# A change to a kernel

A Trainium2 kernel in raw Bass. Each change is traced through the code before it is run; then its result is given, and at the end why.

## The inputs

From the reference program:

~~~python
D_MODEL = 1024
BATCH = 1
SEQ = 256
DEPTH = 1
MEM_LEN = 256
HEAD_DIM = 64
LRU_WIDTH = D_MODEL // 2
LRU_BLOCKS = 8
LRU_BLOCK_W = LRU_WIDTH // LRU_BLOCKS
CONV_W = 4
LRU_C = 8.0
MOBA_HEADS = 4
MOBA_WIDTH = MOBA_HEADS * HEAD_DIM
MOBA_BLOCK = 256
MOBA_TOPK = 3
Q_CHUNK = 128
MEM_HEADS = 4
MEM_WIDTH = MEM_HEADS * HEAD_DIM
MIX_WIDTH = LRU_WIDTH + MOBA_WIDTH + MEM_WIDTH
IN_WIDTH = 2 * LRU_WIDTH + 3 * MOBA_WIDTH + MEM_WIDTH
D_FF = ((8 * D_MODEL // 3 + 127) // 128) * 128
NORM_EPS = 1e-6
DEPTH_2 = 2
CONV_DIM = 512
CONV_WIDTH = 3
NSA_HEADS = 8
NSA_GROUPS = 2
HEADS_PER_GROUP = NSA_HEADS // NSA_GROUPS
ROT_DIM = HEAD_DIM // 4
ROPE_THETA = 500000.0
CMP_BLOCK = 32
CMP_STRIDE = 16
CMP_HIDDEN = 256
SLC_BLOCK = 64
N_SELECT = 16
WINDOW = 512
MEM_HEAD_DIM = 128
D_FF_2 = 2816
Q_BLOCK = 128
EPS = 1e-6
NEG = -1e30
BIG = 1e30
MIX_IN = 3 * CONV_DIM + NSA_HEADS * HEAD_DIM + 6 * NSA_GROUPS * HEAD_DIM + 3 * NSA_HEADS + MEM_HEADS * MEM_HEAD_DIM + 3 * D_MODEL
def setup_inputs(seed=0):
    out = dict(first_inputs(seed))
    for name, value in second_inputs(seed + 1).items():
        if name != "x":
            out[name + "_2"] = value
    return out
def setup_inputs(seed=0):
    import zlib
    import numpy as np
    out = dict(_drawn_inputs(seed))
    spreads = {}
    factors = {'ffn1_norm': 3.093,
     'mix_norm': 3.153,
     'mem_norm': 8.0,
     'lru_a_b': 55.08,
     'lru_x_b': 46.236,
     'moba_q_norm': 8.0,
     'moba_k_norm': 8.0,
     'mem_q_norm': 8.0,
     'mem_k_norm': 8.0,
     'ffn2_norm': 10.843,
     'mem_norm_2': 39.869,
     'cmp_pos_k_2': 64.0,
     'cmp_k_b1_2': 200.0,
     'cmp_v_b1_2': 200.0,
     'lru_conv_b': 4.967,
     'ffn1_norm_pre_2': 38.467,
     'ffn1_norm_post_2': 55.275,
     'mix_norm_post_2': 30.786,
     'cmp_pos_v_2': 8.0,
     'cmp_k_w1_2': 8.0,
     'cmp_k_w2_2': 8.0,
     'cmp_v_w1_2': 8.0,
     'cmp_v_w2_2': 8.0,
     'w_branch_nsa_2': 6.361,
     'ffn2_norm_pre_2': 44.349,
     'ffn2_norm_post_2': 64.0,
     'conv_w_2': 4.635,
     'w_branch_conv_2': 4.719}
    for name, (base, spread) in spreads.items():
        noise = np.random.default_rng([zlib.crc32(name.encode()), seed]).standard_normal(out[name].shape)
        drawn = base * np.exp(spread * noise) if base else spread * noise
        out[name] = __import__('jax').numpy.asarray(drawn.astype(out[name].dtype))
    for name, factor in factors.items():
        out[name] = (out[name] * factor).astype(out[name].dtype)
    return out
~~~

## The kernel

This version passes the check below. Parts that the changes do not touch are left out, as marked.

~~~python
from contextlib import ExitStack
import numpy as np
import concourse.bass as bass
from concourse import mybir
F32 = mybir.dt.float32
F32R = mybir.dt.float32r
I32 = mybir.dt.int32
ALU = mybir.AluOpType
ACT = mybir.ActivationFunctionType
AX_X = mybir.AxisListType.X
P = 128
T = 256
TT = T // P
D = 1024
KD = D // P
# ... lines 16 to 22 left out
HD = 64
MEM_HD = 128
LRU_TILES = 4
# ... lines 26 to 29 left out
N_CMP = T // CMP_STRIDE - 1
CMP_HIDDEN = 256
CMP_PAIRS = CMP_BLOCK // 2
GROUPS = 2
NSA_HEADS = 8
GATES = 3 * NSA_HEADS
ROT = 8
ROPE_THETA = 500000.0
UNIT = 2048
RING = 3
# ... lines 40 to 44 left out
B1_LRU_X, B1_QK, B1_VC, B1_LRU_G, B1_OUT = B1_MEM + 2, B1_MEM + 4, B1_MEM + 6, B1_MEM + 8, B1_MEM + 10
# ... lines 46 to 49 left out
L_CONV = L_MEM + 4
L_KV, L_Q, L_KVS, L_QMEM, L_STEPS = L_CONV + 6, L_CONV + 7, L_CONV + 9, L_CONV + 11, L_CONV + 13
L_MERGE = [L_STEPS + k for k in (0, 3, 6, 7)] + [L_STEPS + k for k in range(8, 16)]
L_CMP = (L_STEPS + 1, L_STEPS + 4)
# ... lines 54 to 56 left out
L_UNITS = L_FFN2 + FFN_UNITS
assert B1_UNITS % RING == 0 and L_UNITS % RING == 0
# ... lines 59 to 74 stand in the diff
             4: (("kcvc", 0),)}
HEADS = {"q": 0, "k": 1, "mem_q": 2, "mem_k": 3}
FIRST_NSA = 4
CONV_STEP = 6
CONV_FREE = 8
def merge_part(n):
    h, b = divmod(n - FIRST_NSA, 3)
    cuts = (0, 6, 11, 2 * KD)
    return (4 + h, cuts[b], cuts[b + 1]) if n >= FIRST_NSA else None
# ... lines 84 to 86 left out
    at = 0
# ... lines 88 to 95 left out
CONST = {}
CONST_N = columns(CONST, [("ident", P), ("causal", 384), ("zero", 1), ("cmp_mask", TT * 16),
                          ("cmp_valid", TT), ("inv_freq", ROT)])
ALIBI_N = 4 * 384
class Section:
    def __init__(self, layer=None):
        self.layer = layer
    def at(self, first, per_layer, k):
        return k if self.layer is None else self.layer * per_layer + (first + k)
    def unit(self, n):
        return self.at(B1_UNITS, L_UNITS, n)
    def landed(self, n):
        return self.at(16 * B1_UNITS // RING, 16 * L_UNITS // RING, 16 * (n // RING + 1))
    def small(self, f):
        return self.at(S1_SMALL, S_SMALL, f)
    def fill(self, f):
        return self.at(F1_FILLS, F_FILLS, f)
# ... lines 113 to 115 left out
class Steps:
    def __init__(self, eng, sem, first, per_layer):
        self.eng, self.sem, self.totals = eng, sem, (first, per_layer)
    def enter(self, sec):
        self.sec, self.n = sec, 0
    def mark(self, ins):
        ins.then_inc(self.sem, 1)
        self.n += 1
        return self.sec.at(*self.totals, self.n)
    def after(self, value):
        self.eng.wait_ge(self.sem, value)
    def link(self, ins):
        self.after(self.mark(ins))
# ... lines 129 to 132 left out
    def __init__(self, q, k, v, bias, scale, keys, causal, m, row, tile, first, last, factor=None):
        self.q, self.k, self.v, self.bias, self.scale = q, k, v, bias, scale
        self.keys, self.causal, self.m, self.row = keys, causal, m, row
        self.tile, self.first, self.last, self.factor = tile, first, last, factor
# ... lines 137 to 149 left out
def build(nc, stream, b1_params, l_params, pre_in, post_in, x_in, mem1_in, mem2_in, pos_in, const_in, alibi_in, out):
    with ExitStack() as ctx:
# ... lines 152 to 161 left out
        raw = new("raw", [P, RING, UNIT])
        hi = new("hi", [P, RING, UNIT], F32R)
        lo = new("lo", [P, RING, UNIT], F32R)
# ... lines 165 to 168 left out
        rot = place("rot", [P, TT, 16, HD], r_scaled)
# ... lines 170 to 176 left out
        lru_y = place("lru_y", [P, LRU_TILES, T], r_memk)
# ... lines 178 to 183 left out
        lru_xb = place("lru_xb", [P, LRU_TILES, T], r_big + 4160)
        lru_r = place("lru_r", [P, LRU_TILES, T], r_big + 4160 + 4096)
        lru_i = place("lru_i", [P, LRU_TILES, T], r_big + 4160 + 2 * 4096)
        lru_m = place("lru_m", [P, LRU_TILES, T], r_big)
        lru_a = place("lru_a", [P, LRU_TILES, T], r_big + 4160 + 3 * 4096)
# ... lines 189 to 191 left out
        merge = place("merge", [P, 3 * KD * T], r_big)
# ... lines 193 to 209 left out
        qT = place("qT", [P, 4, T], r_qT)
        lru_g = place("lru_g", [P, LRU_TILES, T], r_qT)
# ... lines 212 to 218 left out
        qmemT = new("qmemT", [P, 4, T])
# ... lines 220 to 229 left out
        q_sb = place("q_sb", [P, TT, 512], r_pT)
        hT_last = [place(f"hT_last_{part}", [P, 2, T], r_pT + 2048 * n, F32R) for n, part in enumerate(("hi", "lo"))]
        const = new("const", [P, CONST_N])
# ... lines 233 to 243 left out
        trig = new("trig", [P, 2, TT, ROT])
# ... lines 245 to 248 left out
        neg_half = new("neg_half", [P, 32])
# ... lines 250 to 261 left out
        ident = cst("ident")
# ... lines 263 to 267 left out
        work = psum("work")
        def sem(name):
# ... lines 270 to 276 stand in the diff
        xhi_ready, xlo_ready = sem("xhi_ready"), sem("xlo_ready")
        pre_loaded, post_loaded = sem("pre_loaded"), sem("post_loaded")
        silu_ready, h_ready = sem("silu_ready"), sem("h_ready")
        hThi_ready, hTlo_ready = sem("hThi_ready"), sem("hTlo_ready")
        sum0_ready, sum1_ready = sem("sum0_ready"), sem("sum1_ready")
        ysq_ready, x_ready = sem("ysq_ready"), sem("x_ready")
        small_ready, evac_done = sem("small_ready"), sem("evac_done")
        qk_ready, scored, exp_ready, p_ready = sem("qk_ready"), sem("scored"), sem("exp_ready"), sem("p_ready")
        pT_ready, pT_copied = sem("pT_ready"), sem("pT_copied")
        tile_ready, tile_hi, tile_lo = sem("tile_ready"), sem("tile_hi"), sem("tile_lo")
        trig_asked, trig_ready = sem("trig_asked"), sem("trig_ready")
        dve_step, pool_step = sem("dve_step"), sem("pool_step")
        heads_ready, lam_asked, lam_exp, lam_ready = (sem("heads_ready"), sem("lam_asked"), sem("lam_exp"),
                                                      sem("lam_ready"))
        xb_ready, lru_a_ready, m2_ready, mult_ready, lruy_ready, lruhi_ready = (
            sem("xb_ready"), sem("lru_a_ready"), sem("m2_ready"), sem("mult_ready"), sem("lruy_ready"),
            sem("lruhi_ready"))
        lrulo_ready, gelu_ready = sem("lrulo_ready"), sem("gelu_ready")
        gwhi_ready, gwlo_ready = sem("gwhi_ready"), sem("gwlo_ready")
        hi_piece = sem("hi_piece")
        conv_ready, convhi_ready, convlo_ready = sem("conv_ready"), sem("convhi_ready"), sem("convlo_ready")
        rot_ready, cmpx_ready, cmphi_ready, cmplo_ready = (sem("rot_ready"), sem("cmpx_ready"),
                                                           sem("cmphi_ready"), sem("cmplo_ready"))
        br_half, gate_ready = sem("br_half"), sem("gate_ready")
        br_read, merged_ready = sem("br_read"), sem("merged_ready")
        mhi_ready, mlo_ready = sem("mhi_ready"), sem("mlo_ready")
        stored = sem("stored")
        block = ctx.enter_context(nc.Block())
# ... lines 305 to 310 stand in the diff
                    return headT[HD * (h % 2):HD * (h % 2) + HD, 2 * kind + h // 2, :]
                made = []
# ... lines 313 to 332 left out
            for h in range(NSA_HEADS):
                g, pair, row = h // (NSA_HEADS // GROUPS), h // 2, HD * (h % 2)
# ... lines 335 to 384 left out
        def _(sp):
# ... lines 386 to 414 left out
        def _(pool):
# ... lines 416 to 457 left out
        def _(act):
            def split_high(sec, n, trip=0):
                s = n % RING
# ... lines 461 to 475 stand in the diff
            def load_post(sec, r):
                act.dma_start(post, post_in[bass.ds(sec.layer * 3 + r, 1)].to_broadcast([P, D])).then_inc(post_loaded, 16)
# ... lines 478 to 484 left out
            def x_high(sec, k):
                for i in range(TT):
                    for b in range(2):
                        act.wait_ge(xT_ready, sec.at(16, 16, 4 * k + 2 * i + b + 1))
                        nc.scalar.activation(rows_operand(xT_hi, i, b), rows_bank(i, b), ACT.Copy).then_inc(xhi_ready, 1)
# ... lines 490 to 540 left out
            def by_unit(sec, f, n, trip=0):
                act.wait_ge(unit_used, sec.unit(n + 1) + trip * RING)
                return work[:, f % 3, :]
            def by_small(sec, f, k):
                act.wait_ge(small_ready, sec.small(k + 1))
                return work[:, f % 3, :]
            def copy_out(bank, dst, func=ACT.Copy):
                nc.scalar.activation(dst, bank, func).then_inc(evac_done, 1)
            def pair(tile, w):
                return tile[:, 2 * w:2 * w + 2, :].rearrange("p c t -> p (c t)")
# ... lines 551 to 556 left out
            def copy_pT(sec, n, job):
                act.wait_ge(pT_ready, sec.at(*JOBS, n + 1))
                r, w = job.rows(0), job.pt_width()
                nc.scalar.activation(probT[0:r, n % 2, 0:w], acc[0:r, 2, 0:w], ACT.Copy).then_inc(pT_copied, 1)
            def high_tile(sec, job):
                if job.tile_done:
# ... lines 563 to 574 stand in the diff
                    x_half_squares(i, c)
            split_high(sec, B1_FFN1)
# ... lines 577 to 579 left out
            def mem_squares(sec):
                act.wait_ge(mem_loaded, sec.at(16, 16, 16))
                for i in range(TT):
                    nc.scalar.activation(xs[:, i, :], mem_in[:, i, :], ACT.Square, accum_out=sums[:, i:i + 1]).then_inc(sq_ready, 1)
# ... lines 584 to 595 left out
            for w in range(2):
                bank = by_unit(sec, F1_LRU_X + w, B1_LRU_X + w)
                nc.scalar.activation(lru_in[:, 2 * w:2 * w + 2, CONV_W - 1:], bank.rearrange("p (c t) -> p c t", c=2),
                                     ACT.Copy).then_inc(evac_done, 1)
# ... lines 600 to 605 left out
            for i in range(TT):
                bank = by_unit(sec, F1_VC + i, B1_VC + 1)
# ... lines 608 to 614 stand in the diff
                for c in range(2):
                    ct = 2 * (w % 2) + c
                    ins = nc.scalar.activation(dst[:, ct, :], bank[:, T * c:T * c + T], ACT.Sigmoid, bias=bias[:, ct:ct + 1])
                ins.then_inc(evac_done, 1)
            def head_out(name):
                kind = HEADS[name]
                nc.scalar.activation(pair(headT, kind), by_small(sec, F1_HEADS[name], S1_HEADS[name]), ACT.Copy,
                                     scale=b1p("g_heads")[:, kind:kind + 1]).then_inc(evac_done, 1)
# ... lines 623 to 625 left out
            act.wait_ge(evac_done, F1_GATE + 2)
            jobs = jobs_of(sec)
            exps(sec, 0, jobs[0])
            for n, job in enumerate(jobs):
                if n + 1 < len(jobs):
                    exps(sec, n + 1, jobs[n + 1])
                if n == 2:
                    head_out("mem_q")
# ... lines 634 to 646 stand in the diff
            act.wait_ge(evac_done, F1_FILLS)
            nc.scalar.activation(lru_g, lru_g, ACT.Gelu_apprx_tanh).then_inc(gelu_ready, 1)
            split_high(sec, B1_OUT + 3)
            act.wait_ge(lruy_ready, 1)
            nc.scalar.activation(mix_hi[:, 0:LRU_TILES, :], lru_y, ACT.Copy).then_inc(lruhi_ready, 1)
# ... lines 652 to 661 left out
            with act.Fori(0, LAYERS) as layer:
                sec = Section(layer)
                act.dma_start(mem_in, mem2_in.rearrange("(i p) d -> p i d", p=P)).then_inc(mem_loaded, 16)
# ... lines 665 to 694 left out
                bank = by_unit(sec, F_KV, L_KV)
                for c in range(2):
                    for g in range(GROUPS):
                        part = bank[HD * g:HD * g + HD, T * c:T * c + T]
                        nc.scalar.activation(cmp_src[c][0:HD, g, :], part, ACT.Copy)
                        ins = nc.scalar.activation(cmp_src[c][HD:P, g, 0:T - 1], part[:, 1:T], ACT.Copy)
                ins.then_inc(evac_done, 1)
                copy_out(by_small(sec, F_GATE, S_GATE)[0:GATES, 0:T], gate_rows)
# ... lines 703 to 714 stand in the diff
                    dst = rot[:, i, 8:16, :].rearrange("p (s g u) d -> p s g u d", s=2, g=GROUPS)
                    for u in range(2):
# ... lines 717 to 730 stand in the diff
                def step_work(kind, k):
                    if kind == "merge":
# ... lines 733 to 739 stand in the diff
                        bank = by_small(sec, F_HID[k], S_HID[k])
                        for t in range(2):
                            ins = nc.scalar.activation(hid[k][:, t, :], bank[:, GROUPS * N_CMP * t:GROUPS * N_CMP * (t + 1)],
                                                       ACT.Gelu_apprx_tanh, bias=lp(("k_b1", "v_b1")[k])[:, t:t + 1])
                        ins.then_inc(evac_done, 1)
                    elif kind == "rot":
                        copy_out(by_small(sec, F_ROT[k], S_ROT[k]), pair(headT, k))
                    else:
                        bank = by_small(sec, F_KCVC, S_KCVC)
                        nc.scalar.activation(kcT, bank[:, 0:GROUPS * N_CMP], ACT.Copy)
                        copy_out(bank[0:N_CMP, T:T + GROUPS * HD], vc[0:N_CMP, :, :].rearrange("p g d -> p (g d)"))
                def sigmoid(b):
# ... lines 752 to 757 stand in the diff
                        exps(sec, n + 1, jobs[n + 1])
                    for kind, k in STEP_WORK.get(n, ()):
                        step_work(kind, k)
                    if merge_part(n):
                        w, begin, end = merge_part(n)
# ... lines 763 to 765 left out
                            merge_out(w)
                    if n == CONV_STEP:
# ... lines 768 to 776 stand in the diff
                high_tile(sec, jobs[-1])
                split_high(sec, L_BR + 3)
# ... lines 779 to 783 left out
                for c in range(4):
                    act.wait_ge(merged_ready, layer * 4 + c + 1)
                    nc.scalar.activation(pair(merged_hi, c), pair(merged, c), ACT.Copy).then_inc(mhi_ready, 1)
# ... lines 787 to 798 left out
        def _(dve):
            step = Steps(dve, dve_step, DVE_STEPS[0], DVE_STEPS[1])
            def split_low(sec, n, trip=0):
# ... lines 802 to 819 stand in the diff
            def root_ready(sec, p):
                dve.wait_ge(pow_ready, sec.at(*POWS, p + 1))
            def x_scaled(sec, k, p, i):
                if sec.layer is None and k == 0:
                    dve.wait_ge(x_loaded[i], 16)
# ... lines 825 to 836 left out
                nc.vector.tensor_scalar(diag[:, i, :], ident, rstd[:, i:i + 1], ROOT_D, ALU.mult, ALU.mult).then_inc(xs_ready, 1)
# ... lines 838 to 850 left out
            def mem_low(sec, r, gain):
                dve.wait_ge(xhi_ready, sec.at(16, 16, 4 + r + 1))
                for c in range(2):
                    kt = 2 * r + c
                    ins = nc.vector.scalar_tensor_tensor(memT_lo[:, kt, :], work[:, 2 + r % 2, T * c:T * c + T], gain[:, kt:kt + 1],
# ... lines 856 to 934 left out
            def low_tile(sec, job):
                if job.tile_done:
                    dve.wait_ge(tile_hi, sec.at(*TILES, job.tile + 1))
                    high, low = tile_dst(sec, job.tile)
# ... lines 939 to 950 stand in the diff
                mem_scaled(sec, 2)
                lam = b1p("lam")
                step.link(nc.vector.tensor_scalar(lam_t[:, 6, :], lam, -1.0, None, ALU.mult))
# ... lines 954 to 964 left out
            def head_roots(first, n):
                for i in range(TT):
                    part, square = heads1[:, i, first:first + n, :], squares[:, i, first:first + n, :]
                    ins = nc.vector.tensor_tensor(square, part, part, ALU.mult)
# ... lines 969 to 974 left out
            def head_scaled(p, first, n):
                root_ready(sec, p)
                for i in range(TT):
                    part = heads1[:, i, first:first + n, :]
                    ins = nc.vector.tensor_tensor(part, part, rstd[:, 16 * i + first:16 * i + first + n].unsqueeze(2).to_broadcast([P, n, HD]),
# ... lines 980 to 982 left out
            for half in range(2):
# ... lines 984 to 986 left out
                for tap in range(CONV_W):
                    for c in (2 * half, 2 * half + 1):
# ... lines 989 to 994 left out
                        ins = nc.vector.scalar_tensor_tensor(lru_xb[:, c, :], shifted, conv_w[:, c, tap:tap + 1],
# ... lines 996 to 1005 left out
            dve.wait_ge(evac_done, F1_QK + 2)
# ... lines 1007 to 1009 left out
            head_scaled(6, 0, 8)
# ... lines 1011 to 1040 stand in the diff
                ins = nc.vector.tensor_tensor_scan(lru_m[:, c, :], lru_a[:, c, :], lru_xb[:, c, :], 0.0, ALU.mult, ALU.add)
            step.link(ins)
            dve.wait_ge(gelu_ready, 1)
            nc.vector.tensor_tensor(lru_y, lru_m, lru_g, ALU.mult).then_inc(lruy_ready, 1)
            split_low(sec, B1_OUT + 3)
            dve.wait_ge(lruhi_ready, 1)
            nc.vector.tensor_tensor(mix_lo[:, 0:LRU_TILES, :], lru_y, mix_hi[:, 0:LRU_TILES, :].bitcast(F32),
                                    ALU.subtract).then_inc(lrulo_ready, 1)
            split_low(sec, B1_OUT + 4)
            for i in range(TT):
                residual(sec, 1, B1_FFN2 - 1, i, 1.0)
                x_scaled(sec, 3, 8 + i, i)
# ... lines 1053 to 1059 stand in the diff
                                                  None, ALU.mult)
                step.link(ins)
                step.link(nc.vector.tensor_scalar(angle[:, 2, :], angle[:, 1, :], 1.0 / TURN, ROUND, ALU.mult, ALU.add))
# ... lines 1063 to 1068 left out
                nc.vector.tensor_scalar(angle[:, 4, :], angle[:, 3, :], -1.0, PI / 2, ALU.mult, ALU.add).then_inc(trig_asked, 1)
# ... lines 1070 to 1073 left out
            with dve.Fori(0, LAYERS) as layer:
                sec = Section(layer)
                step.enter(sec)
                dve.wait_ge(landed[L_PARAM], sec.landed(L_PARAM))
# ... lines 1078 to 1119 left out
                for c, name in enumerate(("pos_k", "pos_v")):
                    for g in range(GROUPS):
                        base = cmp_src[c][:, g, :]
                        windows = bass.AP(base.tensor, base.offset, [base.ap[0], [2, CMP_PAIRS], [CMP_STRIDE, N_CMP]])
                        ins = nc.vector.tensor_tensor(cmp_x[c][:, :, g, :], windows,
# ... lines 1125 to 1135 left out
                for c in range(2):
                    dve.wait_ge(cmphi_ready, layer * 2 + c + 1)
                    nc.vector.tensor_tensor(cmp_lo[c], cmp_x[c].rearrange("p m g n -> p m (g n)"), cmp_hi[c].bitcast(F32),
                                            ALU.subtract).then_inc(cmplo_ready, 1)
# ... lines 1140 to 1142 left out
                for n, (a, b) in enumerate(((t1, cosines), (t2, sines), (t2, cosines), (t1, sines))):
                    for i in range(TT):
                        ins = nc.vector.tensor_tensor(rope_t[:, n, i], a[:, i], b[:, i], ALU.mult)
                step.link(ins)
                nc.vector.tensor_tensor(t1, rope_t[:, 0], rope_t[:, 1], ALU.subtract)
                nc.vector.tensor_tensor(t2, rope_t[:, 2], rope_t[:, 3], ALU.add).then_inc(rot_ready, 1)
                dve.wait_ge(rot_ready, layer + 1)
                split_low(sec, L_QMEM + 3)
                def step_work(kind, k):
                    if kind == "merge":
                        split_low(sec, L_MERGE[k] + 2)
# ... lines 1154 to 1160 stand in the diff
                    if n + 1 < len(jobs):
                        score(sec, n + 1, jobs[n + 1])
# ... lines 1163 to 1169 stand in the diff
                    if n + 1 < len(jobs):
# ... lines 1171 to 1177 stand in the diff
                    dve.wait_ge(mhi_ready, layer * 4 + c + 1)
                    c2 = slice(2 * c, 2 * c + 2)
                    nc.vector.tensor_tensor(merged_lo[:, c2, :], merged[:, c2, :], merged_hi[:, c2, :].bitcast(F32),
                                            ALU.subtract).then_inc(mlo_ready, 1)
                for w in range(6):
                    split_low(sec, L_BR + w + 2)
                    b, half = w // 2, w % 2
# ... lines 1185 to 1190 left out
                    for k in range(2):
# ... lines 1192 to 1196 left out
                        bank = br_bank(w, k).rearrange("p (c t) -> p c t", c=2)
# ... lines 1198 to 1206 left out
                        ins = nc.vector.tensor_tensor(merged[:, c, :], merged[:, c, :], t, ALU.add)
# ... lines 1208 to 1225 left out
        def _(pe):
# ... lines 1227 to 1230 left out
            def parts_ready(sec, n, trip=0):
                pe.wait_ge(lo_ready, sec.unit(n + 1) + trip * RING)
            def rows_half(n, half, i, dst, a_hi, a_lo, first=0, ready=None):
                s = n % RING
                for q in range(4):
# ... lines 1236 to 1238 left out
                    last = product(dst, a_hi[:, kt, P * i:P * i + P], a_lo[:, kt, P * i:P * i + P],
                                   hi[:, s, 512 * q:512 * q + 512], lo[:, s, 512 * q:512 * q + 512],
                                   half == first and q == 0, half != first and q == 3)
                return last
# ... lines 1243 to 1253 stand in the diff
                for half in range(2):
                    rows_unit(sec, n, f, half, a)
            def channel_steps(bank, n, a, begin=0, end=2 * KD):
                s = n % RING
                for at in range(begin, end):
                    c, kt = divmod(at, KD)
                    w = slice(P * at, P * at + P)
                    last = product(bank[:, T * c:T * c + T], hi[:, s, w], lo[:, s, w], a[0][:, kt, :], a[1][:, kt, :],
                                   kt == 0, kt == KD - 1)
                return last
            def first_unit(sec, n, k, bank):
# ... lines 1265 to 1281 stand in the diff
                    bank_free(sec, f, trip)
                    parts_ready(sec, n, trip)
                last = channel_steps(work[:, f % 3, :], n, a, begin, end)
                if end == 2 * KD:
                    last.then_inc(unit_used, 1)
            def transposes(sec, f, src):
                bank_free(sec, f)
                for c in range(2):
# ... lines 1290 to 1297 stand in the diff
                            last = nc.tensor.matmul(acc[:, 2 * i + b, P * q:P * q + P], xs[:, i, P * (4 * b + q):P * (4 * b + q) + P],
                                                    diag[:, i, :], start=True, stop=True)
                        last.then_inc(xT_ready, 1)
            def mem_transposed(sec, r):
                if r == 0:
                    pe.wait_ge(xs_ready, sec.at(8, 8, 4))
                if r >= 2:
                    pe.wait_ge(xlo_ready, sec.at(16, 16, 4 + r - 1))
# ... lines 1306 to 1310 left out
            def operand_ready(sec, k):
                pe.wait_ge(xlo_ready, sec.at(16, 16, 4 * k + 4))
# ... lines 1313 to 1387 left out
            def turn(sec, n, job):
# ... lines 1389 to 1395 left out
            def values(sec, n, job):
# ... lines 1397 to 1405 left out
                    at += T - span
                if job.tile_done:
# ... lines 1408 to 1414 stand in the diff
            rows_unit(sec, B1_MEM, F1_MEM, 0, (memT_hi, memT_lo))
            x_transposed(sec, 2)
# ... lines 1417 to 1438 left out
            pe.wait_ge(evac_done, F1_HEADS["k"] + 1)
            scores(sec, 0, jobs[0])
            for n, job in enumerate(jobs):
                if n + 1 < len(jobs):
                    if n + 1 == 4:
                        pe.wait_ge(evac_done, F1_HEADS["mem_q"] + 1)
                    scores(sec, n + 1, jobs[n + 1])
# ... lines 1446 to 1453 stand in the diff
            values(sec, len(jobs) - 1, jobs[-1])
            def mixed_ready(kt):
                if kt == LRU_TILES:
# ... lines 1457 to 1464 left out
            with pe.Fori(0, LAYERS) as layer:
                sec = Section(layer)
                pe.wait_ge(unit_used, sec.unit(0))
                pe.sem_inc(unit_used, L_FFN1)
# ... lines 1469 to 1487 left out
                pe.wait_ge(evac_done, sec.fill(F_GATE + 1))
                assert F_GATE_T % 3 == F_GATE % 3
                rows_unit(sec, L_Q, F_Q, 1)
                for i in range(TT):
                    last = nc.tensor.transpose(work[:, F_GATE_T % 3, GATES * i:GATES * i + GATES], gate_rows[:, P * i:P * i + P],
# ... lines 1493 to 1502 stand in the diff
                    bank = work[0:GROUPS * N_CMP, F_CMP[c] % 3, 0:CMP_HIDDEN]
                    for half in range(2):
                        n, pairs = L_CMP[c] + half, CMP_PAIRS // 2
# ... lines 1506 to 1510 left out
                        last.then_inc(unit_used, 1)
# ... lines 1512 to 1516 left out
                def compressed_out():
                    k_w2, v_w2 = (lp(name).rearrange("p (t d) -> p t d", t=2) for name in ("k_w2", "v_w2"))
                    pe.wait_ge(evac_done, sec.fill(F_HID[1] + 1))
# ... lines 1520 to 1529 left out
                def step_work(kind, k):
                    if kind == "merge":
                        channels(sec, L_MERGE[k], F_MERGE[k])
                    elif kind == "cmp":
                        compressed(k)
                    elif kind == "hid":
                        hidden(k)
                    elif kind == "rot":
                        pe.wait_ge(rot_ready, layer + 1)
                        if k == 1:
                            bank_free(sec, F_HID[0])
                        transposes(sec, F_ROT[k], lambda c, i: rot[:, i, 4 * k + 2 * c:4 * k + 2 * c + 2, :].rearrange("p h d -> p (h d)"))
# ... lines 1542 to 1549 stand in the diff
                    if n + 1 < len(jobs):
                        if n + 1 in operands:
                            pe.wait_ge(evac_done, sec.fill(operands[n + 1]))
# ... lines 1553 to 1555 left out
                    if merge_part(n):
                        w, begin, end = merge_part(n)
# ... lines 1558 to 1561 left out
                def branch(w):
# ... lines 1563 to 1573 left out
                    last.then_inc(unit_used, 1)
                pe.wait_ge(convlo_ready, layer + 1)
                pe.wait_ge(evac_done, sec.fill(F_FILLS))
# ... lines 1577 to 1585 left out
                    if kt % 2 == 0:
                        pe.wait_ge(mlo_ready, layer * 4 + (kt // 2 + 1))
# ... lines 1588 to 1595 stand in the diff
def turn_parts():
    rest, parts = TURN, []
# ... lines 1598 to 1632 left out
        at, n = table[name]
# ... lines 1634 to 1640 left out
        at = 64 * (n % 2)
# ... lines 1642 to 1647 left out
        at, n = CONST[name]
# ... lines 1649 to 1660 left out
def lay_out(a):
# ... lines 1662 to 1704 left out
    const, alibi = constants()
# ... lines 1706 to 1708 left out
def kernel(**inputs):
# ... lines 1710 to 1713 left out
    ins = [nc.dram_tensor(name, a.shape, mybir.dt.from_np(a.dtype), kind="ExternalInput").ap() for name, a in arrays.items()]
# ... lines 1715 to 1718 left out
~~~

## The check

Each version is built for the chip and then run in the instruction-level simulator with its race detector on. The run must end, and the outputs must be finite and agree with the reference within bounds. A version can fail by a data race, a semaphore race, a deadlock, NaN or inf, wrong values, a read of memory that it has not written, or a refusal by the build. The simulator fills memory that was never written with NaN and refuses most reads of bytes that still belong to an earlier tile.

## Change 1, to the kernel above

~~~diff
--- before.py
+++ after.py
@@ -59,16 +59,16 @@
 UNITS = B1_UNITS + LAYERS * L_UNITS
 WEIGHTS = UNITS - 1 - 2 * LAYERS
 F1_MEM, F1_LRU_X, F1_QK, F1_VC, F1_GATE, F1_FILLS = 0, 2, 4, 6, 8, 18
-F1_LRU_G = (15, 17)
-F1_HEADS = {"q": 12, "k": 13, "mem_k": 14, "mem_q": 16}
-F_MEMK, F_MEMV, F_CONV, F_KV, F_GATE, F_Q, F_GATE_T, F_KVS, F_PLAIN, F_QMEM = 0, 2, 4, 10, 11, 12, 14, 15, 17, 19
+F1_LRU_G = (16, 17)
+F1_HEADS = {"q": 12, "k": 13, "mem_k": 14, "mem_q": 15}
+F_MEMK, F_MEMV, F_CONV, F_KV, F_GATE, F_Q, F_GATE_T, F_KVS, F_QMEM, F_PLAIN = 0, 2, 4, 10, 11, 12, 14, 15, (17, 20), 18
 F_MERGE = [21, 24, 29, 32] + list(range(34, 42))
 F_CMP, F_HID, F_ROT, F_KCVC, F_FILLS = (22, 27), (26, 31), (23, 25, 28, 30), 33, 42
 assert F1_FILLS % 3 == 0 and F_FILLS % 3 == 0
 S1_GATE, S1_SMALL = 0, 8
 S1_HEADS = {"q": 4, "k": 5, "mem_k": 6, "mem_q": 7}
 S_GATE, S_GATE_T, S_PLAIN, S_ROT, S_HID, S_KCVC, S_SMALL = 0, 1, 2, (4, 5, 7, 8), (6, 9), 10, 11
-STEP_WORK = {0: (("merge", 0), ("cmp", 0)),
+STEP_WORK = {0: (("cmp", 0),),
              1: (("rot", 0), ("merge", 1), ("rot", 1), ("hid", 0)),
              2: (("cmp", 1), ("rot", 2), ("merge", 2), ("rot", 3)),
              3: (("hid", 1), ("merge", 3)),
@@ -270,7 +270,7 @@
             return ctx.enter_context(nc.semaphore(name))
         landed = [sem(f"landed{s}") for s in range(RING)]
         hi_ready, lo_ready, unit_used = sem("hi_ready"), sem("lo_ready"), sem("unit_used")
-        const_in_sem, x_loaded, mem_loaded = sem("const_loaded"), [sem(f"x_loaded{i}") for i in range(TT)], sem("mem_loaded")
+        ident_loaded, x_loaded, mem_loaded = sem("ident_loaded"), [sem(f"x_loaded{i}") for i in range(TT)], sem("mem_loaded")
         tables_loaded, half_set = sem("tables_loaded"), sem("half_set")
         sq_ready, pow_asked, pow_ready = sem("sq_ready"), sem("pow_asked"), sem("pow_ready")
         xs_ready, xT_ready = sem("xs_ready"), sem("xT_ready")
@@ -305,6 +305,7 @@
         POWS = (10, 13)
         JOBS = (8, 28)
         TILES = (4, 8)
+        PIECES = (6, 2 * NSA_HEADS)
         def jobs_of(sec):
             if sec.layer is None:
                 def head(kind, h):
@@ -461,15 +462,12 @@
                 wait(act, unit_used, sec.unit(n - RING + 1) + trip * RING)
                 act.wait_ge(landed[s], sec.landed(n) + trip * 16)
                 nc.scalar.activation(hi[:, s, :], raw[:, s, :], ACT.Copy).then_inc(hi_ready, 1)
-            def high_part(sec, n):
-                w, begin, end = merge_part(n)
-                unit = L_MERGE[w] + 2
-                s = unit % RING
+            def high_piece(sec, n, begin, end):
+                s = n % RING
                 if begin == 0:
-                    act.wait_ge(unit_used, sec.unit(unit - RING + 1))
-                    act.wait_ge(landed[s], sec.landed(unit))
-                piece = slice(P * begin, P * end)
-                nc.scalar.activation(hi[:, s, piece], raw[:, s, piece], ACT.Copy).then_inc(hi_ready if end == 2 * KD else hi_piece, 1)
+                    act.wait_ge(unit_used, sec.unit(n - RING + 1))
+                    act.wait_ge(landed[s], sec.landed(n))
+                nc.scalar.activation(hi[:, s, begin:end], raw[:, s, begin:end], ACT.Copy).then_inc(hi_ready if end == UNIT else hi_piece, 1)
             def load_pre(sec, r):
                 row = r if sec.layer is None else sec.layer * 3 + (3 + r)
                 act.dma_start(pre, pre_in[bass.ds(row, 1)].to_broadcast([P, D])).then_inc(pre_loaded, 16)
@@ -563,12 +561,15 @@
                     act.wait_ge(tile_ready, sec.at(*TILES, job.tile + 1))
                     nc.scalar.activation(tile_dst(sec, job.tile)[0], tile_bank(job.tile), ACT.Copy).then_inc(tile_hi, 1)
             sec = Section()
+            act.dma_start(ident, const_in[:, 0:P]).then_inc(ident_loaded, 16)
             load_pre(sec, 0)
-            act.dma_start(const, const_in).then_inc(const_in_sem, 16)
+            act.dma_start(const[:, P:CONST_N], const_in[:, P:CONST_N]).then_inc(tables_loaded, 16)
             act.dma_start(pos_i, pos_in).then_inc(tables_loaded, 16)
             act.dma_start(alibi.rearrange("p h n -> p (h n)"), alibi_in).then_inc(tables_loaded, 16)
             act.dma_start(mem_in, mem1_in.rearrange("(i p) d -> p i d", p=P)).then_inc(mem_loaded, 16)
             act.sem_inc(hi_ready, 1)
+            act.wait_ge(half_set, 2)
+            nc.scalar.activation(trig[:, 0, 0, :], neg_half[:, 0:ROT], ACT.Square)
             for i in range(TT):
                 act.wait_ge(x_loaded[i], 16)
                 for c in range(2):
@@ -608,7 +609,6 @@
                 nc.scalar.activation(v_sb[:, i, :, :].rearrange("p s n -> p (s n)"), bank[:, 0:T], ACT.Copy)
                 nc.scalar.activation(heads1[:, i, 8:12, :].rearrange("p h d -> p (h d)"), bank[:, T:2 * T],
                                      ACT.Copy).then_inc(evac_done, 1)
-            split_high(sec, B1_LRU_G + 2)
             for w in range(4):
                 bank = by_small(sec, F1_GATE + w, S1_GATE + w)
                 dst, bias = (lru_r, b1p("a_b")) if w < 2 else (lru_i, b1p("x_b"))
@@ -634,13 +634,14 @@
                 if n < LRU_TILES:
                     nc.scalar.activation(lru_a[:, n, :], lru_r[:, n, :], ACT.Exp, scale=lam_t[:, 5, n:n + 1])
                     nc.scalar.activation(lru_m[:, n, :], lru_r[:, n, :], ACT.Tanh, scale=lam_t[:, 6, n:n + 1]).then_inc(lru_a_ready, 1)
-                if n in (1, 3):
-                    copy_out(by_unit(sec, F1_LRU_G[n // 2], B1_LRU_G + n // 2), pair(lru_g, n // 2))
+                g, q = divmod(n, 4)
+                if q == 3:
+                    copy_out(by_unit(sec, F1_LRU_G[g], B1_LRU_G + g), pair(lru_g, g))
                 copy_pT(sec, n, job)
+                high_piece(sec, B1_OUT + g, UNIT // 4 * q, UNIT // 4 * (q + 1))
                 if n:
                     high_tile(sec, jobs[n - 1])
-                if n in (4, 5):
-                    split_high(sec, B1_OUT + n - 3)
+            split_high(sec, B1_OUT + 2)
             act.wait_ge(m2_ready, 1)
             nc.scalar.activation(lru_r, lru_m, ACT.Sqrt).then_inc(mult_ready, 1)
             high_tile(sec, jobs[-1])
@@ -703,12 +704,13 @@
                 split_high(sec, L_Q + 2)
                 split_high(sec, L_Q + 3)
                 for i in range(TT):
-                    bank = by_unit(sec, F_Q + i, L_Q + 1)
-                    nc.scalar.activation(q_sb[:, i, :], bank, ACT.Copy)
-                    nc.scalar.activation(rot[:, i, 0:8, :].rearrange("p h d -> p (h d)"), bank, ACT.Copy).then_inc(evac_done, 1)
+                    copy_out(by_unit(sec, F_Q + i, L_Q + 1), q_sb[:, i, :])
                 bank = by_small(sec, F_GATE_T, S_GATE_T)
                 nc.scalar.activation(gates.rearrange("p i n -> p (i n)"), bank[:, 0:TT * GATES], ACT.Sigmoid).then_inc(evac_done, 1)
                 split_high(sec, L_KVS + 2)
+                act.wait_ge(evac_done, sec.fill(F_Q + TT))
+                for i in range(TT):
+                    nc.scalar.activation(rot[:, i, 0:8, :].rearrange("p h d -> p (h d)"), q_sb[:, i, :], ACT.Copy)
                 split_high(sec, L_KVS + 3)
                 for i in range(TT):
                     bank = by_unit(sec, F_KVS + i, L_KVS + 1).rearrange("p (s kv g d) -> p s kv g d", s=2, kv=2, g=GROUPS)
@@ -717,14 +719,15 @@
                         nc.scalar.activation(dst[:, :, :, u, :], bank[:, :, 0, :, :], ACT.Copy)
                     nc.scalar.activation(v_sb[:, i, :, :].rearrange("p s (g d) -> p s g d", g=GROUPS),
                                          bank[:, :, 1, :, :], ACT.Copy).then_inc(evac_done, 1)
-                for w in range(2):
-                    copy_out(by_small(sec, F_PLAIN + w, S_PLAIN + w), pair(qT, w))
                 act.wait_ge(cmpx_ready, layer * 2 + 2)
                 for c in range(2):
                     nc.scalar.activation(cmp_hi[c], cmp_x[c].rearrange("p m g n -> p m (g n)"), ACT.Copy).then_inc(cmphi_ready, 1)
                 for w in range(2):
                     split_high(sec, L_QMEM + w + 2)
-                    copy_out(by_unit(sec, F_QMEM + w, L_QMEM + w), pair(qmemT, w))
+                    copy_out(by_unit(sec, F_QMEM[w], L_QMEM + w), pair(qmemT, w))
+                    if w == 0:
+                        for t in range(2):
+                            copy_out(by_small(sec, F_PLAIN + t, S_PLAIN + t), pair(qT, t))
                 act.wait_ge(conv_ready, layer + 1)
                 def merge_out(w):
                     copy_out(by_unit(sec, F_MERGE[w], L_MERGE[w]), merge[:, 512 * w:512 * w + 512])
@@ -733,7 +736,7 @@
                         split_high(sec, L_MERGE[k] + 2)
                         merge_out(k)
                     elif kind == "cmp":
-                        for half in range(2):
+                        for half in range(k, 2):
                             split_high(sec, L_CMP[k] + half + 2)
                         copy_out(by_unit(sec, F_CMP[k], L_CMP[k] + 1)[0:GROUPS * N_CMP, 0:CMP_HIDDEN], cmp_rows[k])
                     elif kind == "hid":
@@ -752,6 +755,7 @@
                     g = merge[:, KD * T * b:KD * T * (b + 1)]
                     nc.scalar.activation(g, g, ACT.Sigmoid).then_inc(gate_ready, 1)
                 jobs = jobs_of(sec)
+                step_work("merge", 0)
                 exps(sec, 0, jobs[0])
                 for n, job in enumerate(jobs):
                     if n + 1 < len(jobs):
@@ -768,9 +772,12 @@
                         nc.scalar.activation(br_hi[0], conv_y, ACT.Copy).then_inc(convhi_ready, 1)
                     copy_pT(sec, n, job)
                     if merge_part(n):
-                        high_part(sec, n)
+                        w, begin, end = merge_part(n)
+                        high_piece(sec, L_MERGE[w] + 2, P * begin, P * end)
                     if n:
                         high_tile(sec, jobs[n - 1])
+                    if n == 1:
+                        split_high(sec, L_CMP[1] + 2)
                 act.wait_ge(evac_done, sec.fill(F_FILLS))
                 sigmoid(BRANCHES[0])
                 split_high(sec, L_BR + 2)
@@ -802,18 +809,14 @@
                 s = n % RING
                 dve.wait_ge(hi_ready, sec.unit(n + 1) + trip * RING)
                 nc.vector.tensor_tensor(lo[:, s, :], raw[:, s, :], hi[:, s, :].bitcast(F32), ALU.subtract).then_inc(lo_ready, 1)
-            def low_part(sec, n):
-                w, begin, end = merge_part(n)
-                unit = L_MERGE[w] + 2
-                s = unit % RING
-                if end == 2 * KD:
-                    dve.wait_ge(hi_ready, sec.unit(unit + 1))
+            def low_piece(sec, n, begin, end, count):
+                s = n % RING
+                if end == UNIT:
+                    dve.wait_ge(hi_ready, sec.unit(n + 1))
                 else:
-                    h, b = divmod(n - FIRST_NSA, 3)
-                    dve.wait_ge(hi_piece, sec.at(0, 2 * NSA_HEADS, 2 * h + b + 1))
-                piece = slice(P * begin, P * end)
-                ins = nc.vector.tensor_tensor(lo[:, s, piece], raw[:, s, piece], hi[:, s, piece].bitcast(F32), ALU.subtract)
-                if end == 2 * KD:
+                    dve.wait_ge(hi_piece, sec.at(*PIECES, count))
+                ins = nc.vector.tensor_tensor(lo[:, s, begin:end], raw[:, s, begin:end], hi[:, s, begin:end].bitcast(F32), ALU.subtract)
+                if end == UNIT:
                     ins.then_inc(lo_ready, 1)
             def ask_root(c, parts):
                 nc.vector.tensor_scalar(var[:, c:c + 1], parts[:, 0:1], parts[:, 1:2], D * EPS, ALU.add, ALU.add).then_inc(pow_asked, 1)
@@ -939,12 +942,11 @@
                     nc.vector.tensor_tensor(low, tile_bank(job.tile), high.bitcast(F32), ALU.subtract).then_inc(tile_lo, 1)
             sec = Section()
             step.enter(sec)
-            dve.wait_ge(const_in_sem, 16)
+            dve.sem_inc(lo_ready, 1)
+            dve.wait_ge(ident_loaded, 16)
             for i in range(TT):
                 x_scaled(sec, 0, i, i)
             x_low(sec, 0)
-            dve.wait_ge(landed[0], 16)
-            dve.sem_inc(lo_ready, 1)
             split_low(sec, B1_FFN1)
             split_low(sec, B1_FFN1 + 1)
             def begin():
@@ -1011,30 +1013,36 @@
             split_low(sec, B1_VC + 3)
             dve.wait_ge(evac_done, F1_VC + 2)
             head_roots(8, 4)
-            split_low(sec, B1_LRU_G + 2)
             head_scaled(7, 8, 4)
+            def out_low(n):
+                u, q = divmod(n, 4)
+                low_piece(sec, B1_OUT + u, UNIT // 4 * q, UNIT // 4 * (q + 1), 3 * u + q + 1)
             jobs = jobs_of(sec)
-            dve.wait_ge(tables_loaded, 32)
+            dve.wait_ge(tables_loaded, 48)
             score(sec, 0, jobs[0])
             normalise(sec, 0, jobs[0])
             for n, job in enumerate(jobs):
                 if n + 1 < len(jobs):
                     score(sec, n + 1, jobs[n + 1])
                     normalise(sec, n + 1, jobs[n + 1])
-                if n == 1:
-                    dve.wait_ge(evac_done, F1_GATE + 4)
-                    xi = step.mark(nc.vector.tensor_tensor(lru_xb, lru_xb, lru_i, ALU.mult))
-                elif n == 6:
-                    dve.wait_ge(lru_a_ready, LRU_TILES)
-                    step.link(nc.vector.tensor_tensor(lru_y, lru_a, lru_a, ALU.mult))
-                    nc.vector.scalar_tensor_tensor(lru_m, lru_y, 1.0, lru_m, ALU.add, ALU.mult).then_inc(m2_ready, 1)
+                if 1 <= n <= LRU_TILES:
+                    c = n - 1
+                    if c == 0:
+                        dve.wait_ge(evac_done, F1_GATE + 4)
+                    xi = step.mark(nc.vector.tensor_tensor(lru_xb[:, c, :], lru_xb[:, c, :], lru_i[:, c, :], ALU.mult))
+                    dve.wait_ge(lru_a_ready, c + 1)
+                    step.link(nc.vector.tensor_tensor(lru_y[:, c, :], lru_a[:, c, :], lru_a[:, c, :], ALU.mult))
+                    ins = nc.vector.scalar_tensor_tensor(lru_m[:, c, :], lru_y[:, c, :], 1.0, lru_m[:, c, :], ALU.add, ALU.mult)
+                    if c == LRU_TILES - 1:
+                        ins.then_inc(m2_ready, 1)
                 if n:
+                    out_low(n - 1)
                     low_tile(sec, jobs[n - 1])
-                if n in (4, 5):
-                    split_low(sec, B1_OUT + n - 3)
+            out_low(len(jobs) - 1)
             dve.wait_ge(mult_ready, 1)
             step.link(nc.vector.memset(lru_r[:, :, 0:1], 1.0))
             low_tile(sec, jobs[-1])
+            split_low(sec, B1_OUT + 2)
             step.after(xi)
             step.link(nc.vector.tensor_tensor(lru_xb, lru_xb, lru_r, ALU.mult))
             for c in range(LRU_TILES):
@@ -1053,7 +1061,7 @@
             x_low(sec, 3)
             split_low(sec, B1_FFN2 + 1)
             def angles():
-                dve.wait_ge(tables_loaded, 32)
+                dve.wait_ge(tables_loaded, 48)
                 step.link(nc.vector.tensor_copy(angle[:, 0, 0:TT], pos_i))
                 for i in range(TT):
                     ins = nc.vector.tensor_scalar(angle[:, 1, ROT * i:ROT * i + ROT], cst("inv_freq"), angle[:, 0, i:i + 1],
@@ -1154,7 +1162,12 @@
                     elif kind == "cmp":
                         for half in range(2):
                             split_low(sec, L_CMP[k] + half + 2)
+                def merge_low(n):
+                    w, begin, end = merge_part(n)
+                    h, b = divmod(n - FIRST_NSA, 3)
+                    low_piece(sec, L_MERGE[w] + 2, P * begin, P * end, 2 * h + b + 1)
                 jobs = jobs_of(sec)
+                step_work("merge", 0)
                 score(sec, 0, jobs[0])
                 normalise(sec, 0, jobs[0])
                 for n, job in enumerate(jobs):
@@ -1163,7 +1176,7 @@
                     for kind, k in STEP_WORK.get(n, ()):
                         step_work(kind, k)
                     if merge_part(n - 1):
-                        low_part(sec, n - 1)
+                        merge_low(n - 1)
                     if n == CONV_STEP + 1:
                         dve.wait_ge(convhi_ready, layer + 1)
                         nc.vector.tensor_tensor(br_lo[0], conv_y, br_hi[0].bitcast(F32), ALU.subtract).then_inc(convlo_ready, 1)
@@ -1171,7 +1184,7 @@
                         normalise(sec, n + 1, jobs[n + 1])
                     if n:
                         low_tile(sec, jobs[n - 1])
-                low_part(sec, len(jobs) - 1)
+                merge_low(len(jobs) - 1)
                 partial = []
                 gate = merge.rearrange("p (b c t) -> p b c t", b=3, c=KD)
                 def merged_low(c):
@@ -1243,11 +1256,10 @@
             def bank_free(sec, f, trip=0):
                 wait(pe, evac_done, sec.fill(f - 2) + trip * 3)
             def rows_unit(sec, n, f, half, a=(xT_hi, xT_lo)):
-                if half == 0:
-                    for i in range(TT):
+                parts_ready(sec, n + half)
+                for i in range(TT):
+                    if half == 0:
                         bank_free(sec, f + i)
-                parts_ready(sec, n + half)
-                for i in range(TT):
                     last = rows_half(n + half, half, i, work[:, (f + i) % 3, :], *a)
                 last.then_inc(unit_used, 1)
             def rows(sec, n, f, a=(xT_hi, xT_lo)):
@@ -1265,17 +1277,16 @@
                 s = n % RING
                 pe.wait_ge(hi_ready, sec.unit(n + 1))
                 for turn, (w, a) in enumerate(((hi, xT_hi), (hi, xT_lo), (lo, xT_hi))):
-                    if turn == 0:
-                        pe.wait_ge(xhi_ready, sec.at(16, 16, 4 * k + 4))
-                    elif turn == 1:
-                        operand_ready(sec, k)
-                    else:
+                    if turn == 2:
                         parts_ready(sec, n)
-                    for c in range(2):
-                        for kt in range(KD):
-                            at = P * (KD * c + kt)
-                            last = nc.tensor.matmul(bank[:, T * c:T * c + T], w[:, s, at:at + P], a[:, kt, :],
-                                                    start=(turn, c, kt) == (0, 0, 0), stop=(turn, c, kt) == (2, 1, KD - 1))
+                    for b in range(2):
+                        if turn < 2:
+                            pe.wait_ge((xhi_ready, xlo_ready)[turn], sec.at(16, 16, 4 * k + 2 + b + 1))
+                        for c in range(2):
+                            for kt in range(4 * b, 4 * b + 4):
+                                at = P * (KD * c + kt)
+                                last = nc.tensor.matmul(bank[:, T * c:T * c + T], w[:, s, at:at + P], a[:, kt, :],
+                                                        start=(turn, c, kt) == (0, 0, 0), stop=(turn, c, kt) == (2, 1, KD - 1))
                 return last
             def channels(sec, n, f, trip=0, a=(xT_hi, xT_lo), begin=0, end=2 * KD):
                 if begin == 0:
@@ -1290,8 +1301,13 @@
                     for i in range(TT):
                         last = nc.tensor.transpose(work[:, f % 3, T * c + P * i:T * c + P * i + P], src(c, i), ident)
                 last.then_inc(small_ready, 1)
+            def keep_clock(n):
+                for _ in range(n):
+                    nc.tensor.matmul(work[:, 3, 0:P], ident, ident, start=True, stop=True)
             def x_transposed(sec, k):
                 for i in range(TT):
+                    if k != 2:
+                        keep_clock(WAITING[sec.layer is None, k][i])
                     pe.wait_ge(xs_ready, sec.at(8, 8, x_norm_at(k) + i + 1))
                     for b in range(2):
                         for q in range(4):
@@ -1408,7 +1424,7 @@
                     last.then_inc(tile_ready, 1)
             sec = Section()
             pe.sem_inc(unit_used, 1)
-            pe.wait_ge(const_in_sem, 16)
+            pe.wait_ge(ident_loaded, 16)
             x_transposed(sec, 0)
             ffn(sec, B1_FFN1, 0, 0, mem=True)
             operand_ready(sec, 1)
@@ -1446,8 +1462,8 @@
                 if n == 2:
                     pe.wait_ge(heads_ready, 3)
                     head_turn("mem_q")
-                if n < 4:
-                    channels(sec, B1_LRU_G + n // 2, F1_LRU_G[n // 2], begin=KD * (n % 2), end=KD * (n % 2 + 1))
+                g, q = divmod(n, 4)
+                channels(sec, B1_LRU_G + g, F1_LRU_G[g], begin=4 * q, end=4 * q + 4)
                 turn(sec, n, job)
                 if n:
                     values(sec, n - 1, jobs[n - 1])
@@ -1493,10 +1509,10 @@
                                                ident[0:GATES, 0:GATES])
                 last.then_inc(small_ready, 1)
                 rows(sec, L_KVS, F_KVS)
+                channels(sec, L_QMEM, F_QMEM[0])
                 for w in range(2):
                     transposes(sec, F_PLAIN + w, lambda c, i: q_sb[:, i, P * (2 * w + c):P * (2 * w + c) + P])
-                for w in range(2):
-                    channels(sec, L_QMEM + w, F_QMEM + w)
+                channels(sec, L_QMEM + 1, F_QMEM[1])
                 def compressed(c):
                     pe.wait_ge(cmplo_ready, layer * 2 + c + 1)
                     bank_free(sec, F_CMP[c])
@@ -1542,8 +1558,9 @@
                     else:
                         compressed_out()
                 assert F_HID[0] - 2 > F_CMP[0] and F_ROT[3] + 1 >= F_HID[1] - 2 > F_CMP[1]
-                operands = {0: F_QMEM + 2, FIRST_NSA: F_ROT[3] + 1, FIRST_NSA + 2: F_KCVC + 1}
+                operands = {0: F_QMEM[1] + 1, FIRST_NSA: F_ROT[3] + 1, FIRST_NSA + 2: F_KCVC + 1}
                 jobs = jobs_of(sec)
+                step_work("merge", 0)
                 pe.wait_ge(evac_done, sec.fill(operands[0]))
                 scores(sec, 0, jobs[0])
                 for n, job in enumerate(jobs):
@@ -1588,8 +1605,9 @@
                 output(sec, L_OUT, (merged_hi, merged_lo), merged_pair)
                 x_transposed(sec, 3)
                 ffn(sec, L_FFN2, 1, F_FILLS)
+WAITING = {(True, 0): (16, 0), (True, 3): (2, 3), (False, 0): (14, 0), (False, 3): (0, 10)}
 POOL_STEPS = 23
-DVE_STEPS = (45, 60)
+DVE_STEPS = (51, 60)
 PI = float(np.float32(np.nextafter(np.float32(np.pi), np.float32(0))))
 TURN = float(2 * np.pi)
 ROUND = 1.5 * 2.0 ** 23
~~~

### Trace

1. Diff in order.
- Constants: fills F1_LRU_G (16,17), mem_q 15, F_QMEM (17,20), F_PLAIN 18. STEP_WORK[0] loses merge 0.
- Semaphores: const_in_sem becomes ident_loaded. PIECES = (6, 16) is added.
- ACT: high_part becomes high_piece. The ident and const DMAs are split. A warm-up Square writes trig. The B1_OUT splits become quarters. The rot copies come from q_sb. The qT copies and merge 0 move. The L_CMP[1]+2 split moves.
- DVE: low_piece is added, the wait on landed[0] is removed, tables_loaded is waited at 48, and the LRU work is per tile.
- PE: rows_unit waits are reordered, first_unit goes by b, keep_clock writes work bank 3, LRU_G runs in quarters, and QMEM/PLAIN/merge 0 are reordered.
- WAITING is added and DVE_STEPS becomes 51.

2. B1 fills. Is evac order equal to fill number? mem_k is 14. `head_out("mem_q")` at n=2 is 15, LRU_G[0] at n=3 is 16, and LRU_G[1] at n=7 is 17, so the total is 18 = F1_FILLS. On PE, fill 16 uses bank 1 from n=0 with evac_done >= 14, so fill 13 has left. Fill 15 uses bank 0 at n=2 with >= 13. Fill 17 uses bank 2 with >= 15. At n=3 the wait before scores(4) is F1_HEADS["mem_q"]+1 = 16, which ACT reaches at its n=2. The three banks never overlap.

3. LRU_G quarters. `begin=4*q, end=4*q+4`: n=0 covers steps 0..3 and n=3 covers 12..15 with end = 16, so unit_used rises there. ACT waits on it at n=3, before copy_pT; PE issues those channels before turn(3). No cycle arises.

4. Pieces in B1. At n=0, high_piece(B1_OUT, 0, 512) waits for unit_used >= B1_OUT-2 and for landed. At n=3, end = 2048 raises hi_ready. At n=4 it waits for B1_OUT-1, meaning LRU_G was used, true since n=3. hi_piece gets 3 per unit, 6 in total. out_low counts are 1,2,3 and 4,5,6; quarter 3 waits on hi_ready. DVE does out_low(n-1) in trip n, behind ACT's trip n-1. In a layer the base is 6+16*layer and 2h+b+1 runs 1..16: it agrees with PIECES. split_high(B1_OUT+2) follows the loop, then +3, so the unit order is kept.

5. DVE LRU work. At n=1, c=0 waits lru_a_ready 1, given by ACT at n=0; at n=4, c=3 waits 4, given at n=3. exps(n+1) needs score(n+1), which DVE does in trip n, so no cycle. The square is linked before the product reads lru_y. m2_ready follows c=3. Steps: the old code had one mark and one link; now there are four and four, +6, and 45+6 = 51. lru_y lies at r_memk and is now written from n=1 instead of n=6. B1 heads are read from headT as printed; the other users of r_memk are left out.

6. first_unit. Increments arrive as 4k+2i+b+1, so 4k+3 covers both token tiles for kt 0..3, and 4k+4 the rest. ACT prints that order; the order in x_low is left out. start is set only at (0,0,0), the first matmul with b=0. By the Trainium skill's PSUM page it clears the bits of the whole bank, so the c=1 half's first matmul overwrites. stop falls on the last one.

7. keep_clock writes work bank 3 before the xs_ready wait. Does a reader remain? mem_low reads bank 2+r%2, but operand_ready(sec,1) lies before the later phases. With k=3, PE has consumed the low tiles through the output product. Between ffn phases the hidden parts derive from work banks 0 and 1, not bank 3. Keys (True/False, 0/3) cover the calls with k other than 2, since k=1 counts memory. ident is waited for through ident_loaded.

8. Constants. The rest of const, pos_i and alibi share tables_loaded: 3*16 = 48, and both printed waits ask for 48. DVE's first use before that is ident, covered. The warm-up Square waits half_set >= 2; its increments are left out. trig is later rewritten by the trig step, after trig_asked.

9. Removed `dve.wait_ge(landed[0], 16)`. It preceded lo_ready's first increment and DVE's parameter reads, such as `lam = b1p("lam")` in begin(). Units 1 and 2 land on landed[1] and landed[2]. Unit 3 lands at landed[0] >= 32, the full sum of both transfers, and DVE's split_low of it waits hi_ready >= 4 behind ACT's wait. So reads after unit 3's split are ordered. Whether begin() is called after that split is left out. With both DMAs in flight, 32 stays unambiguous; a remaining wait at 16 is not printed.

10. Layer order. Evacs: KVS 15,16; QMEM[0] 17; PLAIN 18,19; QMEM[1] 20; merge 0 is 21. PE issues the same order. transposes(18) waits evac >= 16 in section terms, past F_Q+TT = 14, so q_sb is written. The rot copies wait for 14 on ACT itself, and the last KVS evac follows them. PE's operands[0] is 21.

11. Layer splits on ACT: L_STEPS+2 before the loop; +3,+4 at n=0; +5 at n=1, then +6 at its end; +7 (half 1 only) and +8 at n=2. That is in sequence. The +6 split needs unit +3 used, and merge_out(1) waited for that. DVE reaches +6 at n=2.

12. merge_out(0) now precedes exps(0) and so no longer stands behind scored. It writes merge[:, 0:512] at r_big after conv_ready and after PE used L_STEPS. Whether a rope buffer shares those bytes is left out.

13. rows_unit: parts_ready comes first, then bank_free(f+i) directly before each product. Every first write of a bank still has its wait.

14. Weighing. All printed counts, fills and slots agree. The riskiest access is DVE's parameter read after the removed landed[0] wait, closed by hi_ready of unit 3 if begin() comes later; next is merge 0's early write. Neither becomes a fault on the printed lines. The forecast is a pass, with a data race as the main alternative.

Verdict before the run: it passes the check (chance of passing: 69 in 100).

### Result

The version passed the check.

## Why change 1 passed

A near version deadlocked:

~~~text
DeadlockException: Deadlock detected!
simulate(): machine quiescent with 31 timeline(s) still parked — deadlock:
  core 0 I-2265: parked on SemWait { wait: SyncWait { sync_type: semaphore, id: 131, ant_name: Some("qk_ready"), wait_mode: sem_ge_imm, wait_value: Some(5), wait_reg: None }, receive_overhead_ns: 7 }
  core 0 I-341: parked on SemWait { wait: SyncWait { sync_type: semaphore, id: 113, ant_name: Some("pow_asked"), wait_mode: sem_ge_imm, wait_value: Some(9), wait_reg: None }, receive_overhead_ns: 35 }
[cut]
~~~

From that version to this one:

~~~diff
--- before.py
+++ after.py
@@ -60,6 +60,6 @@
 WEIGHTS = UNITS - 1 - 2 * LAYERS
 F1_MEM, F1_LRU_X, F1_QK, F1_VC, F1_GATE, F1_FILLS = 0, 2, 4, 6, 8, 18
-F1_LRU_G = (15, 17)
-F1_HEADS = {"q": 12, "k": 13, "mem_k": 14, "mem_q": 16}
+F1_LRU_G = (16, 17)
+F1_HEADS = {"q": 12, "k": 13, "mem_k": 14, "mem_q": 15}
 F_MEMK, F_MEMV, F_CONV, F_KV, F_GATE, F_Q, F_GATE_T, F_KVS, F_QMEM, F_PLAIN = 0, 2, 4, 10, 11, 12, 14, 15, (17, 20), 18
 F_MERGE = [21, 24, 29, 32] + list(range(34, 42))
~~~

The fragile place is the number of the fills around `head_out("mem_q")`. LRU_G[0] is now spread over four turns, so its last quarter and its evacuation fall in trip 3, after mem_q in trip 2. Fifteen fills (0 to 14) are evacuated before mem_q, which makes `evac_done` 16. PE, before `scores(sec, 4, ...)` in trip 3, waits for `F1_HEADS["mem_q"] + 1`. With `"mem_q": 15` that is 16, and it is met.

The near version kept `"mem_q": 16`, so PE waits for 17. The seventeenth increment is the copy of LRU_G[0]. ACT makes it only after `unit_used`, which PE raises in `channels(...)` of that same trip, behind the wait. ACT itself stands first at `exps(sec, 4, ...)`, which needs score 4. The message fits: an instruction is parked on `qk_ready` at 5, the scores of job index 4, which PE never issues; likely this is DVE. The `pow_asked` wait at 9 is likely downstream.

The old order evacuated LRU_G[0] in trip 1, before mem_q, and so 15 and 16 were right there. The rule comes from the code: `evac_done` is a running count, so a fill's number must be its place in evacuation order.

On a chip. No chip run of this version is shown, and a pass in the simulator leaves that open.

The trace in hindsight. The forecast was right. Step 2 decided it: it placed mem_q at 15, LRU_G[0] at 16, and matched PE's wait of 16 to ACT's trip 2, the exact count that the near version missed. Recounted: eight LRU steps against two give 51; the piece counts are 6 and 16 per layer; merge 0 is fill 21. Steps 6, 7, 8, 9 and 12 rested partly on left-out lines: the order in `x_low`, the left-out calls of `x_transposed`, the increments of `half_set`, where `begin()` is called, and the overlay at `r_big`. The pass settles those doubts for the simulator's run only. Step 14 ranked the parameter read as riskiest and did not name the mem_q wait, where the near version broke.

To carry over. When a PSUM fill's production is spread over later loop trips and its evacuation moves past another fill's, recount every wait on the running evacuation count, and check that the increment it needs does not come from work issued behind that same wait.
